# Two-layer adaptively modulated transformer with two attention mixers and gated feed-forward

A Trainium2 kernel in Tile, and a series of changes to it. Each change is traced through the code, then its result is given.

Each layer normalises and modulates the tokens, runs two attention mixers, merges and projects them with sigmoid gates, and ends in a SiLU-gated feed-forward. Outside `ada`, the `w_ada0` products of `first` and `gate_up`'s Strassen-like tiles, weights stream through `Weights`: raw tiles of tag `wf` are split into high and low float32r parts (mostly `wh`, `wl`, three slots each), and each product with a weight is a sum of three TensorE matmuls. Activations share the 34 slots of tag `u`. `gate_up` computes its first `PLAIN` tiles plainly and the others with a Strassen-like scheme whose operands are sums of weight and activation quarters. Issue order is the order of the code, helped by `defer`, which issues work when `self.pe` has advanced the clock far enough; Tile adds the semaphores.

## The inputs

The reference program's inputs, by name, type and shape:

~~~text
x: float32 [1, 512, 1024]
c: float32 [1, 1024]
ctx: float32 [1, 256, 1024]
c_ctx: float32 [1024]
w_ada: float32 [2, 1024, 6144]
b_ada: float32 [2, 6144]
norm1_g: float32 [2, 1024]
norm2_g: float32 [2, 1024]
w_in: float32 [2, 1024, 3584]
q_norm_g: float32 [2, 64]
k_norm_g: float32 [2, 64]
sink_a: float32 [2, 8]
w_proj_a: float32 [2, 512, 1024]
w_proj_b: float32 [2, 512, 1024]
w_out: float32 [2, 1024, 1024]
w_ffn_gate: float32 [2, 1024, 2816]
w_ffn_up: float32 [2, 1024, 2816]
w_ffn_down: float32 [2, 2816, 1024]
final_norm_g: float32 [1024]
~~~

## The kernel

This version passes the check below. Parts that the changes do not touch are left out, as marked.

~~~python
from collections import deque
from contextlib import ExitStack
import numpy as np
import concourse.bacc as bacc
import concourse.bass as bass
import concourse.tile as tile
from concourse import mybir
from concourse.bass_utils import run_bass_kernel_spmd
from concourse.masks import make_identity
F32 = mybir.dt.float32
F32R = mybir.dt.float32r
BF16 = mybir.dt.bfloat16
AF = mybir.ActivationFunctionType
ALU = mybir.AluOpType
AX = mybir.AxisListType
P = 128
D = 1024
KD = D // P
SEQ = 512
CTX = 256
TOK = SEQ + CTX
DEPTH = 2
HD = 64
GRID_W = 64
DFF = 2816
NF = DFF // P
GROUPS = ((0, 7), (7, 7), (14, 8))
UNITS = 34
ADA_RATE = 0.35
FAST = (True, True)
PLAIN = 2
ROPE_LATER = ((0.0, 9.0, 12.0, 5.0), (0.0, 0.0, 0.0, 6.0))
AHEAD = 7
SLOTS = 5
EPS = 1e-6
BIG = 1e30
SCALE = HD ** -0.5
C_QA, C_KA, C_VA, C_QB, C_KB, C_VB, C_GA, C_GB = 0, 512, 640, 768, 1280, 1408, 1536, 2560
SHUF = [(i + 16) % 32 for i in range(32)]
class Weights:
    def __init__(self, nc, pool, ahead):
# ... lines 42 to 44 left out
        self.done = {}
        self.at = 0
        self.aux = None
    def add(self, ap):
        self.todo.append(ap)
    def load(self, i):
        if i < len(self.todo) and i not in self.raw and i not in self.done:
            ap = self.todo[i]
            n = ap.shape[1]
            t = self.pool.tile([P, 1024], F32, name=f"wf{i}", tag="wf", bufs=3)
            self.nc.sync.dma_start(out=t[:, :n], in_=ap)
            self.raw[i] = (t, n)
    def split(self, i, engine=None, tiles=None):
        if i >= len(self.todo) or i in self.done:
            return
        self.load(i)
        t, n = self.raw.pop(i)
        hi, lo = tiles or [self.pool.tile([P, 1024], F32R, name=f"w{x}{i}", tag=f"w{x}", bufs=3) for x in "hl"]
        self.done[i] = (hi, lo)
        high = lambda: self.nc.scalar.activation(hi[:, :n], t[:, :n], AF.Copy)
        low = lambda: (engine or (self.nc.vector if self.aux is None else self.nc.gpsimd)).tensor_tensor(lo[:, :n], t[:, :n], hi[:, :n], ALU.subtract)
        if self.aux is None:
            high()
            low()
        else:
            self.aux.append((high, low))
# ... lines 71 to 76 left out
    def get(self, ahead=None):
        ahead = self.ahead if ahead is None else ahead
        i = self.at
        self.at += 1
        for j in range(ahead + 1):
            self.split(i + j)
        if ahead >= 0:
            self.load(i + ahead + 1)
        return self.done.pop(i)
def build(tc, nc, a):
    with ExitStack() as es:
        es.enter_context(tc.manual_schedule())
        cst = es.enter_context(tc.tile_pool(name="cst", bufs=1))
        up = es.enter_context(tc.tile_pool(name="up", bufs=UNITS))
        wp = es.enter_context(tc.tile_pool(name="wp", bufs=3))
        sp = es.enter_context(tc.tile_pool(name="sp", bufs=4))
        psS = es.enter_context(tc.tile_pool(name="psS", bufs=2, space=bass.MemoryType.PSUM))
        psM = es.enter_context(tc.tile_pool(name="psM", bufs=4, space=bass.MemoryType.PSUM))
        Kernel(tc, nc, a, cst, up, wp, sp, psS, psM).run()
def pe_us(n):
    return max(n / 2400 + 0.0025, 0.107)
def drain(gen):
    for _ in gen:
        pass
class Kernel:
# ... lines 102 to 114 left out
    def unit(self, s, dt=F32):
        return self.up.tile([P, TOK], dt, name=self.nm(s), tag="u")
    def extra(self, s, dt=F32):
        return self.xp.tile([P, TOK], dt, name=self.nm(s), tag="x", bufs=8)
    def bank(self, s):
        return self.psM.tile([P, 512], F32, name=self.nm(s), tag="m")
    def wide(self, s):
        return self.psS.tile([P, 1024], F32, name=self.nm(s), tag="s")
    def small(self, s, shape, bufs=4, dt=F32):
        return self.sp.tile(shape, dt, name=self.nm(s), tag=s, bufs=bufs)
    def const(self, s, shape, dt=F32):
        return self.cst.tile(shape, dt, name=s, tag=s)
    def pe(self, us):
        self.clock += us
        while self.late and self.late[0][0] <= self.clock:
            self.late.pop(0)[2]()
    def defer(self, us, fn):
        self.n += 1
        self.late.append((self.clock + us, self.n, fn))
        self.late.sort(key=lambda t: t[:2])
    def flush(self):
        while self.late:
            self.late.pop(0)[2]()
    def background(self, n=None):
        for _ in range(self.rate if n is None else n):
            for dot in self.bgload:
                dot()
            self.bgload = self.bg.popleft()() if self.bg else ()
    def split(self, src, hi, lo):
        self.nc.scalar.activation(hi, src, AF.Copy)
        self.nc.vector.tensor_tensor(lo, src, hi, ALU.subtract)
    def weight_order(self, l):
        a, W = self.a, self.W
        idx = {m: i for i, m in enumerate([0, 1, 2, 3, 4, 6, 7, 8, 9, 10] + list(range(12, 28)))}
        win = lambda m: W.add(a["w_in"][l, idx[m]])
        for m in (4, 0, 1, 2):
            win(m)
        for m in range(2):
            W.add(a["w_v"][l, m])
        for m in (3, *range(12, 20), 10, 6, 7, 8, 9, *range(20, 28)):
            win(m)
        for m in range(8):
            W.add(a["w_proj"][l, m])
        for _ in range(2):
            for m in range(8):
                W.add(a["w_out"][l, m])
        if FAST[l]:
            for f in range(2 * PLAIN):
                W.add(a["w_gu"][l, f])
        for g, (f0, fn) in enumerate(GROUPS):
            for f in range(2 * f0, 2 * (f0 + fn)):
                if not FAST[l]:
                    W.add(a["w_gu"][l, f])
            for _ in range(2 if g == len(GROUPS) - 1 else 1):
                for m in range(8):
                    W.add(a[f"w_dn{g}"][l, m])
    def run(self):
        nc, a = self.nc, self.a
# ... lines 173 to 209 left out
    def first(self, tiles, fourth):
# ... lines 211 to 218 left out
        def load(i):
            if i < len(parts):
                half, j, k = parts[i]
                raw[i] = self.ap.tile([P, 2, 512], F32, name=self.nm("wa"), tag="wa", bufs=4)
# ... lines 223 to 230 left out
        def prep_tiles():
            return [self.ap.tile([P, 1024], F32R, name=self.nm(f"wa{x}"), tag=f"wa{x}", bufs=3) for x in "hl"]
# ... lines 233 to 258 left out
        def copy(half, j):
            row = self.ap.tile([4, 512], F32, name=self.nm("row"), tag="row", bufs=1)
# ... lines 261 to 391 left out
    def ada(self, l, f, both):
        nc = self.nc
        t = self.wp.tile([P, 1024], F32, name=self.nm("wa"), tag="wf", bufs=3)
        nc.sync.dma_start(out=t, in_=self.a["w_ada"][l, f])
        def dot(s):
            junk = self.wp.tile([P, 1024], BF16, name=self.nm("junk"), tag="junk", bufs=1)
            acc = self.small("acc", [P, 1])
            nc.vector.scalar_tensor_tensor(junk, t, 1.0, self.crow[:, s, :], ALU.mult, ALU.mult, accum_out=acc)
            nc.vector.tensor_tensor(self.mod[l][s][:, f:f + 1], acc, self.bada[:, l, f:f + 1], ALU.add)
# ... lines 401 to 440 left out
    def norm_steps(self, l, j, c0, c1, rb):
# ... lines 442 to 445 left out
        t = [None] * KD
        def times(i, eng=nc.vector):
            t[i] = self.unit("t")
            eng.tensor_tensor(t[i][:, c0:c1], xt[i][:, c0:c1], rb[:, :c1 - c0], ALU.mult)
        def affine(i, eng=nc.gpsimd):
            for s, (t0, t1) in enumerate(((0, SEQ), (SEQ, TOK))):
                b0, b1 = max(c0, t0), min(c1, t1)
# ... lines 453 to 459 left out
        def high(i):
            if c0 == 0:
                hh[i], hl[i] = self.unit("hh", F32R), self.unit("hl", F32R)
            nc.scalar.activation(hh[i][:, c0:c1], t[i][:, c0:c1], AF.Copy)
        def low(i):
            nc.vector.tensor_tensor(hl[i][:, c0:c1], t[i][:, c0:c1], hh[i][:, c0:c1], ALU.subtract)
        return times, affine, high, low
    def norm(self, l, j, c0, c1, pace):
# ... lines 468 to 470 left out
        def two(r):
            times, affine, high, low = self.norm_steps(l, j, c0, c1, self.spread(r, c0, c1))
            def step(i):
                if i < KD:
                    times(i)
                    affine(i)
                if 1 <= i <= KD:
                    high(i - 1)
                if i >= 2:
                    low(i - 2)
# ... lines 481 to 492 left out
    def weight(self, ahead=None):
        w = self.W.get(ahead)
        self.background()
        return w
    def job(self, w, chunk, evac, xs=None, pre=None):
# ... lines 498 to 509 left out
        evac(ps, c0, c1)
    def dense(self, chunks, evac, xs=None):
        w = self.weight()
        for c in chunks:
            yield from self.job(w, c, evac, xs)
    def dense_first(self, tiles):
        ws = [self.weight(2 - i) for i in range(3)]
        for i in range(max(len(c) for c, _ in tiles)):
            if i:
                self.flush()
            jobs = [self.job(w, chunks[i], evac, pre=self.W.prepare if i else None) for w, (chunks, evac) in zip(ws, tiles) if i < len(chunks)]
            if i:
                for _ in range(6):
                    for job in jobs[:2]:
                        yield next(job)
            for job in jobs:
                yield from job
    def rope(self, x):
        nc = self.nc
        sw, t = self.unit("sw"), self.unit("rt")
        nc.gpsimd.tensor_tensor(t[:, :SEQ], x[:, :SEQ], self.cos, ALU.mult)
        nc.vector.stream_shuffle(sw[:, :SEQ], x[:, :SEQ], SHUF)
        nc.vector.tensor_tensor(sw[:, :SEQ], sw[:, :SEQ], self.sin, ALU.mult)
        nc.vector.tensor_tensor(x[:, :SEQ], t[:, :SEQ], sw[:, :SEQ], ALU.add)
    def head_stats(self, sq, n, r):
        st = self.bank("hst")
        for t in range(n // P):
            self.nc.tensor.matmul(st[:, 2 * t:2 * t + 2], sq[:, t * P:(t + 1) * P], self.blk, start=True, stop=True)
        self.rstd_cols(st[:, :2 * (n // P)], 2 * (n // P), HD, r)
    def q_tile(self, l, mx, m, n):
        nc = self.nc
        x = self.unit("q")
        self.Q[mx][m] = x
        sq = self.unit("qsq") if mx else None
        nt = n // P
        def evac(ps, c0, c1):
            if mx:
                nc.scalar.activation(sq[:, c0:c1], ps, AF.Square)
                nc.scalar.activation(x[:, c0:c1], ps, AF.Copy, scale=self.qkg[:, l, 0:1])
            else:
                nc.scalar.activation(x[:, c0:c1], ps, AF.Copy, scale=-SCALE)
            if c1 < n:
                return
            if mx:
                self.defer(1.5, stat)
            put_off = ROPE_LATER[mx][m]
            if put_off:
                self.defer(put_off, lambda: self.rope(x))
            else:
                self.rope(x)
        def stat():
            r = self.rq[:, m, :nt, :]
            self.head_stats(sq, n, r.rearrange("p t h -> p (t h)"))
            self.defer(3.0, scale)
        def scale():
            r = self.rq[:, m, :nt, :]
            nc.vector.tensor_scalar(r, r, SCALE, None, ALU.mult)
            nc.vector.tensor_scalar(self.nrq[:, m, :nt, :], r, -1.0, None, ALU.mult)
        return evac
    def k_tile(self, l, mx):
        nc = self.nc
        x = self.unit("k")
        sq = self.unit("ksq") if mx else None
        def evac(ps, c0, c1):
            if mx:
                nc.scalar.activation(sq[:, c0:c1], ps, AF.Square)
                nc.scalar.activation(x[:, c0:c1], ps, AF.Copy, scale=self.qkg[:, l, 1:2])
# ... lines 577 to 584 left out
        def stat():
            r = self.small("rk", [P, 12])
            self.head_stats(sq, TOK, r)
            self.defer(3.0, lambda: widen(r))
        def widen(r):
            rx = self.unit("rkx")
            nc.vector.tensor_copy(rx.rearrange("p (a d) -> p a d", d=64), r.unsqueeze(2).to_broadcast([P, 12, 64]))
            self.defer(1.6, lambda: scale(rx))
        def scale(rx):
            rb = self.wide("rkb")
            for t in range(TOK // P):
# ... lines 596 to 614 left out
    def v_tiles(self):
        nc = self.nc
        w = [self.weight(2), self.weight(1)]
        self.V = self.vp.tile([P, TOK // P, 4, P], F32R, name=self.nm("v"), tag="v")
        for t in range(TOK // P):
            ps = self.bank("v")
            ts = slice(t * P, (t + 1) * P)
            for k in range(KD):
                wh, wl = w[k // 4]
                ks = slice((k % 4) * 256, (k % 4 + 1) * 256)
                nc.tensor.matmul(ps[:, :256], self.hh[k][:, ts], wl[:, ks], start=(k == 0), stop=False)
                nc.tensor.matmul(ps[:, :256], self.hl[k][:, ts], wh[:, ks], start=False, stop=False)
                nc.tensor.matmul(ps[:, :256], self.hh[k][:, ts], wh[:, ks], start=False, stop=(k == KD - 1))
                self.pe(3 * pe_us(256))
                yield
            self.split(ps[:, :256].rearrange("p (g d) -> p g d", g=4), self.V[:, t, :, 0:64], self.V[:, t, :, 64:128])
    def keys(self, mx, n):
        if n >= 4:
            return [4, 5]
        lat = list(range(max(n - 1, 0), min(n + 1, 3) + 1)) if mx == 0 else [0, 1, 2, 3]
        return lat + [4, 5]
    def att_queries(self, u):
        nc = self.nc
        n = u["n"]
        q = self.Q[u["mx"]][u["hp"]][:, n * P:(n + 1) * P]
        st = u["q"] = self.tp.tile([P, 2 * P], F32R, name=self.nm("qs"), tag="qs", bufs=4)
        for i in range(2):
            h0, l0 = (0, 64) if i == 0 else (64, 0)
            c = slice(i * P, (i + 1) * P)
            nc.scalar.activation(st[h0:h0 + 64, c], q[h0:h0 + 64], AF.Copy)
            nc.gpsimd.tensor_tensor(st[l0:l0 + 64, c], q[h0:h0 + 64], st[h0:h0 + 64, c], ALU.subtract)
    def att_scores(self, u, i):
        nc = self.nc
        l, mx, n, hp, kt = u["l"], u["mx"], u["n"], u["hp"], u["kt"]
        kh, kl = self.K[mx][hp // 2]
        nl = (len(kt) - 2) * P
        h = 2 * hp + i
        S = self.wide("S")
        q = u["q"][:, i * P:(i + 1) * P]
        if nl:
            d = S[:, 512 - nl:512]
            s0 = slice(kt[0] * P, kt[0] * P + nl)
            nc.tensor.matmul(d, q, kl[:, s0], start=True, stop=False)
            nc.tensor.matmul(d, q, kh[:, s0], start=False, stop=True)
        d = S[:, 512:768]
        nc.tensor.matmul(d, q, kl[:, 512:768], start=True, stop=False)
        nc.tensor.matmul(d, q, kh[:, 512:768], start=False, stop=True)
        s = S[:, 512 - nl:768]
        ngm = self.small("ngm", [P, 1], 4)
        if mx == 0:
            c = l * 8 + h
            sv = s
            if n == 0:
                mk = self.mask[:, P:]
            elif n == 3:
                mk = bass.AP(self.mask.tensor, self.mask.offset, [self.mask.ap[0], [3 * P, 2], [1, 2 * P]])
                sv = s.rearrange("p (a b) -> p a b", a=2)
            elif n < 4:
                mk = self.mask
            else:
                mk = self.mask[:, 3 * P:]
            nc.vector.tensor_tensor_reduce(sv, sv, mk, 1.0, self.nsink[:, c:c + 1], ALU.add, ALU.min, ngm)
        else:
            mxc = self.small("mx", [P, 1], 4)
            nc.vector.tensor_reduce(mxc, s, AX.X, ALU.max)
            nc.vector.tensor_scalar(ngm, mxc, self.nrq[:, hp, n, i:i + 1], None, ALU.mult)
        u[i] = (s, ngm)
    def att_exp(self, u, i):
        nc = self.nc
        l, mx, n, hp = u["l"], u["mx"], u["n"], u["hp"]
        s, ngm = u[i]
        if i == 0:
            u["den"] = self.small("den", [P, 2, 2], 4)
        den = u["den"]
        pt = u["p", i] = self.unit("p")
        sc = self.rq[:, hp, n, i:i + 1] if mx else -1.0
        nc.scalar.activation(pt[:, :len(u["kt"]) * P], s, AF.Exp, bias=ngm, scale=sc, accum_out=den[:, 0, i:i + 1])
        if mx == 0:
            c = l * 8 + 2 * hp + i
            nc.scalar.activation(den[:, 1, i:i + 1], self.sink[:, c:c + 1], AF.Exp, bias=ngm)
    def att_normalise(self, u, end=False):
        nc = self.nc
        den = u["den"]
        rec = self.small("rec", [P, 2], 4)
        if u["mx"] == 0:
            nc.vector.tensor_tensor(den[:, 0, :], den[:, 0, :], den[:, 1, :], ALU.add)
        nc.vector.reciprocal(rec, den[:, 0, :])
        for i in range(2):
            pt = u["p", i][:, :len(u["kt"]) * P]
            if end and i == 0:
                nc.scalar.activation(pt, pt, AF.Copy, scale=rec[:, i:i + 1])
            else:
                nc.gpsimd.tensor_scalar(pt, pt, rec[:, i:i + 1], 1.0, ALU.mult, ALU.mult)
    def att_transpose(self, u, c):
        nc = self.nc
        if c == 0:
            u["pt"] = [self.pp.tile([P, 6, 256], F32R, name=self.nm("pt"), tag="pt", bufs=4) for _ in range(2)]
        j0 = 2 * c
        jn = min(2, len(u["kt"]) - j0)
        if jn <= 0:
            return None
        ps = self.bank("pt")
        for j in range(jn):
            for i in range(2):
                o = (2 * j + i) * P
                nc.tensor.transpose(ps[:, o:o + P], u["p", i][:, (j0 + j) * P:(j0 + j + 1) * P], self.ident)
        dst = [t[:, j0:j0 + jn, :].rearrange("p a b -> p (a b)") for t in u["pt"]]
        return ps[:, :jn * 256], dst
    def att_values(self, u):
# ... lines 724 to 730 left out
    def att_bottom(self, u):
        u["bot"] = self.tp.tile([64, 256], F32, name=self.nm("bot"), tag="bot", bufs=2)
# ... lines 733 to 739 left out
    def attention(self, units, tail=()):
        nc = self.nc
        N = len(units)
# ... lines 743 to 745 left out
        for i in range(N + 4):
            credit += ADA_RATE
            a, t, v, y = at(i), at(i - 2), at(i - 3), at(i - 4)
            def high(r):
                if r:
                    nc.scalar.activation(r[1][0], r[0], AF.Copy)
            def low(r):
                if r:
                    nc.vector.tensor_tensor(r[1][1], r[0], r[1][0], ALU.subtract)
            b = at(i - 1)
            if y:
                self.att_sum(y)
            if b:
                self.att_exp(b, 1)
            if a:
                self.att_scores(a, 0)
            if b:
                self.att_normalise(b, i == N)
            yield i
            r = self.att_transpose(t, 0) if t else None
            high(r)
            low(r)
            yield i
            r = self.att_transpose(t, 1) if t else None
            high(r)
            if self.W.aux:
                aux = list(self.W.aux.popleft())
            elif credit >= 1:
                credit -= 1
                aux = list(self.bgload)
                self.bgload = self.bg.popleft()() if self.bg else ()
            if aux:
                aux.pop(0)()
            if i >= N:
                cut = 0 if i == N else 2 if i < N + 3 else 3
                now, tail = tail[:cut], tail[cut:]
                for act, _ in now:
                    act()
            yield i
            low(r)
            if a:
                self.att_exp(a, 0)
# ... lines 788 to 804 left out
    def load_gates(self, m, n):
        if m < 8:
            self.gate[m] = [self.unit("ga"), self.unit("gb")]
            for b in range(2):
                self.nc.sync.dma_start(out=self.gate[m][b][:, :n], in_=self.xg[8 * b + m][:, :n])
# ... lines 810 to 814 left out
    def branch(self, Y, b, i):
        y = self.Q[b][i]
        Y[b][i] = []
        def act():
            hi, lo = self.unit("yh", F32R), self.unit("yl", F32R)
            Y[b][i] += [hi, lo]
            self.nc.scalar.activation(hi[:, :self.n_tok], y[:, :self.n_tok], AF.Copy)
# ... lines 822 to 824 left out
        return act, dve
    def units_of(self, l, mx, nb):
        return [{"l": l, "mx": mx, "n": n, "hp": hp, "kt": self.keys(mx, n)} for hp in range(4) for n in ((0, 4, 1, 2, 5, 3) if nb == 6 else range(nb))]
    def mix(self, units, fill, us, share, rest=0.0, tail=()):
        N = len(units)
# ... lines 830 to 854 left out
        for high, low in aux:
            high()
            low()
    def gates(self, base, n, chunks):
        nc = self.nc
        for m in range(8):
            t = self.unit("g")
            def evac(ps, c0, c1, t=t, m=m):
                nc.scalar.activation(t[:, c0:c1], ps, AF.Copy)
                if c1 == n:
                    nc.scalar.dma_start(out=self.xg[base + m][:, :n], in_=t[:, :n])
            yield from self.dense(chunks, evac)
# ... lines 867 to 869 left out
    def layer(self, l):
        with self.tc.tile_pool(name="tp", bufs=1, reuse_waits="tile") as self.tp:
            self.cos, self.sin, self.mask = (self.tp.tile([P, n], F32, name=self.nm(s), tag=s) for s, n in (("cos", SEQ), ("sin", SEQ), ("mask", 5 * P)))
            if l:
                self.load_tables()
            Y = self.mixers(l)
            self.cos = self.sin = self.mask = None
        self.rest(l, Y)
    def mixers(self, l):
# ... lines 879 to 888 left out
        self.K = [None, None]
        start = [(kchunks, self.k_tile(l, 0)), (halves, self.q_tile(l, 0, 0, n)), (halves, self.q_tile(l, 0, 1, n))]
        if l == 0:
            with tc.tile_pool(name="ap", bufs=3) as self.ap:
                self.first(start, (chunks, self.q_tile(l, 0, 2, n)))
            nc.sync.dma_start(out=self.crow, in_=self.a["crow"].to_broadcast([P, 2, D]))
            nc.scalar.activation(self.crow, self.crow, AF.Silu)
            nc.vector.tensor_scalar(self.nsink, self.sink, -1.0, None, ALU.mult)
            for f in list(range(16, 24)) + list(range(32, 40)) + list(range(24, 32)):
                self.bg.append(lambda f=f: self.ada(l, f, not last))
        else:
            drain(self.dense_first(start))
            drain(self.dense(chunks, self.q_tile(l, 0, 2, n)))
        self.xt = None
        with tc.tile_pool(name="vp", bufs=1) as self.vp, tc.tile_pool(name="pp", bufs=4) as self.pp:
            self.rate = 1
            self.rate = 0
            drain(self.v_tiles())
            self.rate = 1
            units = self.units_of(l, 0, nb)
            for u in units[:2]:
                self.att_queries(u)
            drain(self.dense(chunks, self.q_tile(l, 0, 3, n)))
            nc.scalar.activation(self.small("warm", [P, 1], 1), self.eps, AF.Exp)
            self.rate = 0
            fill = self.gates(0, n, chunks)
            self.mix(units, fill, gus, 0.6)
            drain(fill)
            self.rate = 1
            self.K[0] = None
            self.rq = self.small("rq", [P, 4, 6, 2], 1)
            self.nrq = self.small("nrq", [P, 4, 6, 2], 1)
            drain(self.dense(kchunks, self.k_tile(l, 1)))
            units = self.units_of(l, 1, nb)
            for m in range(4):
                if m == 3:
                    for u in units[:2]:
                        self.att_queries(u)
                drain(self.dense(chunks, self.q_tile(l, 1, m, n)))
            self.rate = 0
            fill = self.gates(8, n, chunks)
            Y = [[None] * 4, [None] * 4]
# ... lines 931 to 940 left out
    def rest(self, l, Y):
# ... lines 942 to 948 left out
        with ExitStack() as es:
            self.xp = es.enter_context(tc.tile_pool(name="xp", bufs=1, reuse_waits="tile"))
            tq = ExitStack()
            if fast:
                self.tq = tq.enter_context(tc.tile_pool(name="tq", bufs=1, side="right", reuse_waits="tile"))
# ... lines 954 to 956 left out
            if not fast:
                self.feed(l, last, n, chunks, halves, streams)
        if fast:
            with tc.tile_pool(name="xa", bufs=1, reuse_waits="tile") as self.xa:
                self.gate_up(l, last, n, tq)
            with tc.tile_pool(name="xp", bufs=1, reuse_waits="tile") as self.xp:
                self.down(l, last, n, chunks, halves, streams)
    def merge(self, n, halves, Y):
        nc = self.nc
        gate = self.gate
        mt = []
        for m in range(8):
            self.load_gates(m + 1, n)
            self.rate = int(m > 0)
            wh, wl = self.weight()
            hi, lo = self.unit("mh", F32R), self.extra("ml", F32R)
            g = gate[m]
            for h, (c0, c1) in enumerate(halves):
                cs = slice(c0, c1)
                for b in range(2):
                    ps = self.bank("pr")[:, :c1 - c0]
                    for k in range(4):
                        self.pe(self.mm3(ps, (wh[:, b * 512:], wl[:, b * 512:]), Y[b][k], k, c0, c1, k == 0, k == 3))
                    nc.vector.tensor_tensor(g[b][:, cs], g[b][:, cs], ps, ALU.mult)
                nc.gpsimd.tensor_tensor(g[0][:, cs], g[0][:, cs], g[1][:, cs], ALU.add)
                if h == 0:
                    self.sigmoid(m + 1, n)
                self.defer(1.2, lambda g=g, hi=hi, lo=lo, cs=cs: self.split(g[0][:, cs], hi[:, cs], lo[:, cs]))
            mt.append((hi, lo))
        self.gate = None
        return mt
    def residual(self, l, streams, ps, x, c0, c1, gate):
        for s, t0, t1 in streams:
            b0, b1 = max(c0, t0), min(c1, t1)
            if b1 > b0:
                self.nc.vector.scalar_tensor_tensor(x[:, b0:b1], ps[:, b0 - c0:b1 - c0], self.mod[l][s][:, gate:gate + 1],
                                                    x[:, b0:b1], ALU.mult, ALU.add)
    def project(self, l, last, n, halves, streams, mt):
        nc = self.nc
        self.xt = []
        def load_x(m):
            if m < 8:
                x = self.unit("x")
                src = self.a["x"][m] if l == 0 else self.xs[m][:, :n]
                nc.sync.dma_start(out=x[:, :n], in_=src)
                self.xt.append(x)
        load_x(0)
        load_x(1)
        for i, c in enumerate(halves):
            for m in range(8):
                if i == 0:
                    load_x(m + 2)
                def evac(ps, c0, c1, m=m):
                    self.residual(l, streams, ps, self.xt[m], c0, c1, 16 + m)
                    self.defer(0.2, lambda: self.square(m, c0, c1))
                drain(self.dense([c], evac, mt))
            if i == 0:
                self.background(len(self.bg) + 1)
                for s in range(1 if last else 2):
                    self.ada_scale(l, 1, s)
            if FAST[l]:
                if i == 0:
                    self.norm_half(l, n, *c)
            else:
                self.norm(l, 1, *c, 0.5 if i else 2.0)
        self.rate = 0
    def ada_tiles(self):
        for ll, f, both in [(0, f, True) for f in range(40, 48)] + [(1, f, f < 16) for f in (*range(16), *range(16, 24), *range(32, 40), *range(24, 32), *range(40, 48))]:
            self.bg.append(lambda ll=ll, f=f, both=both: self.ada(ll, f, both))
    def feed(self, l, last, n, chunks, halves, streams):
        nc = self.nc
        if not last:
# ... lines 1029 to 1050 left out
        if last:
            self.flush()
    def down_group(self, l, last, chunks, halves, streams, end, act, step=lambda m: None):
        nc = self.nc
        if end and not last:
# ... lines 1056 to 1075 left out
    def high(self, op, j, x, hw):
        self.H[op][j] = self.up.tile([P, TOK], F32R, name=self.nm("H"), tag="u")
        self.nc.scalar.activation(self.H[op][j][:, :hw], x, AF.Copy)
    def low(self, op, j, x, hw, eng=None):
        (eng or self.nc.vector).tensor_tensor(self.H[op][j][:, hw:2 * hw], x, self.H[op][j][:, :hw], ALU.subtract)
# ... lines 1081 to 1090 left out
    def norm_half(self, l, n, c0, c1):
# ... lines 1092 to 1098 left out
        def two(r):
            rb = self.spread(r, c0, c1)
            def step(i):
                if i < KD:
                    t[i] = self.tq.tile([P, hw], F32, name=self.nm("t"), tag="t", bufs=15)
                    nc.vector.tensor_tensor(t[i], self.xt[i][:, c0:c1], rb[:, :hw], ALU.mult)
                    self.modulated(l, i, t[i], c0, c1, nc.gpsimd)
                if 1 <= i <= KD:
                    self.high("21" if i > 4 else "11", (i - 1) % 4, t[i - 1], hw)
                if i >= 2:
                    self.low("21" if i > 5 else "11", (i - 2) % 4, t[i - 2], hw)
# ... lines 1110 to 1112 left out
    def gate_up(self, l, last, n, tq):
# ... lines 1114 to 1119 left out
        S = [{} for _ in range(NF)]
# ... lines 1121 to 1128 left out
        def op2(pool, n, tag, bufs):
            return tuple(pool.tile([P, n], F32R, name=self.nm(tag + x), tag=tag + x, bufs=bufs) for x in "hl")
        def load_g(f):
            if f < NF:
                S[f]["G"] = self.wp.tile([P, 1024], F32, name=self.nm("rawG"), tag="wf", bufs=3)
                nc.sync.dma_start(out=S[f]["G"], in_=self.a["w_gu"][l, 2 * f])
        def load_u(f):
            if f < NF:
                S[f]["U"] = self.xa.tile([P, 1024], F32, name=self.nm("rawU"), tag="rawU", bufs=2)
# ... lines 1138 to 1142 left out
        def new_24(f):
            S[f]["S24"] = op2(self.wp, 1024, "w", 3) if f % 2 else op2(self.xa, 1024, "v", 1)
        def new_13(f):
            S[f]["S13"] = op2(self.xa, 1024, "s", 1)
        def new_a22(f):
            S[f]["A22"] = op2(self.xa, 512, "z", 1)
        def prep_g(f):
            if f < NF:
                S[f]["A1"] = op2(self.wp, 1024, "w", 3)
                self.split(S[f]["G"], *S[f]["A1"])
        def prep_s(f):
            if f < NF:
                s = S[f]["S"] = self.xa.tile([P, 1024], F32, name=self.nm("S"), tag="S", bufs=1)
                G, U = S[f]["G"], S[f]["U"]
                nc.vector.scalar_tensor_tensor(s[:, :512], U[:, :512], -1.0, U[:, 512:], ALU.mult, ALU.subtract)
                nc.vector.tensor_tensor(s[:, 512:], G[:, :512], U[:, :512], ALU.add)
        def prep_s2(f):
            if f < NF:
                G, s = S[f]["G"], S[f]["S"]
                nc.gpsimd.tensor_tensor(G[:, :512], G[:, :512], s[:, :512], ALU.subtract)
                nc.gpsimd.tensor_tensor(G[:, 512:], G[:, 512:], G[:, :512], ALU.add)
        def prep_13(f):
            if f < NF:
                new_13(f)
                self.split(S[f]["S"], *S[f]["S13"])
        def prep_24(f):
            if f < NF:
                new_24(f)
                self.split(S[f]["G"], *S[f]["S24"])
        def prep_a22(f):
            new_a22(f)
            self.split(S[f]["U"][:, 512:], *S[f]["A22"])
            load_u(f + 2)
# ... lines 1176 to 1180 left out
        def q5(f):
            prod(S[f]["a"], S[f]["S13"], 0, "T1", False)
        def p1(f):
            S[f]["a"] = self.wide("a")[:, :hw]
            prod(S[f]["a"], S[f]["A1"], 0, "11", True)
        def p2(f):
            S[f]["b"] = self.bank("b")[:, :hw]
            prod(S[f]["b"], S[f]["A1"], 512, "21", True)
# ... lines 1189 to 1192 left out
        def ev_s1(f):
            S[f]["s"] = self.unit("s")
            nc.scalar.activation(S[f]["s"][:, lo_], S[f]["a"], AF.Copy)
        def ev_c11(f):
            s = S[f]["s"][:, lo_]
            nc.vector.tensor_tensor(s, S[f]["b"], s, ALU.add)
        def ev_sum(f, cs):
            if cs is lo_:
                S[f]["t"] = self.unit("t")
            nc.scalar.activation(S[f]["t"][:, cs], S[f]["a"], AF.Copy)
        def ev_diff(f, cs):
            t = S[f]["t"][:, cs]
            nc.vector.tensor_tensor(t, S[f]["d"], t, ALU.subtract)
        def silu1(f):
            s = S[f]["s"][:, lo_]
            nc.scalar.activation(s, s, AF.Silu)
        def ev_c12(f):
            nc.scalar.activation(S[f]["s"][:, hi_], S[f]["a"], AF.Silu)
        def ev_act(f):
            s = S[f]["s"][:, :n]
            nc.vector.tensor_tensor(s, s, S[f]["t"][:, :n], ALU.mult)
        def store(f):
            nc.sync.dma_start(out=self.acts[f][:, :n], in_=S[f]["s"][:, :n])
            S[f] = None
        c0, c1 = hw, n
        t, tt = [None] * KD, []
        def plain(i, half, ws, ps=None):
            ps = self.bank("d")[:, :hw]
            for k in range(KD):
                x = H[("11", "12", "21", "22")[half + k // 4 * 2]][k % 4]
                wh, wl = ws
                ks = slice(k * P, (k + 1) * P)
                nc.tensor.matmul(ps, wl[:, ks], x[:, lo_], start=k == 0, stop=False)
                nc.tensor.matmul(ps, wh[:, ks], x[:, hi_], start=False, stop=False)
                nc.tensor.matmul(ps, wh[:, ks], x[:, lo_], start=False, stop=k == KD - 1)
                self.pe(3 * pe_us(hw))
                yield
            f = i // 2
            cs = hi_ if half else lo_
            if i % 2 == 0:
                if not half:
                    S[f]["s"] = self.unit("s")
                evs.append(lambda: nc.scalar.activation(S[f]["s"][:, cs], ps, AF.Silu))
            else:
                evs.append(lambda: nc.vector.tensor_tensor(S[f]["s"][:, cs], S[f]["s"][:, cs], ps, ALU.mult))
        evs = deque()
        def times(i, eng):
            t[i] = (self.tq.tile([P, hw], F32, name=self.nm("t"), tag="t", bufs=15) if i < KD - 1 else self.unit("t"))[:, :hw]
            nc.vector.tensor_tensor(t[i], xt[i][:, c0:c1], rb[:, :hw], ALU.mult)
            self.modulated(l, i, t[i], c0, c1, eng)
        def spill(i):
            nc.sync.dma_start(out=self.xs[i][:, :n], in_=xt[i][:, :n])
            xt[i] = None
        J = range(4)
# ... lines 1247 to 1255 left out
        drain(g)
        evs.popleft()()
        rb = self.spread(r, c0, c1)
        g = plain(1, 0, w[1])
        for k in range(KD + 2):
            if k < KD:
                times(k, (nc.gpsimd, nc.scalar)[k % 2])
            if 1 <= k <= KD:
                self.high("12" if k <= 4 else "22", (k - 1) % 4, t[k - 1], hw)
            if k >= 2:
                self.low("12" if k < 6 else "22", (k - 2) % 4, t[k - 2], hw)
            if k == 2:
                drain(g)
            if k == 5:
                evs.popleft()()
                drain(plain(2, 0, w[2]))
                new_13(PLAIN)
                self.W.split(self.W.at, tiles=S[PLAIN]["S13"])
            if k == 9:
                evs.popleft()()
        jobs = [plain(i, 1, w[i]) for i in range(2)]
        for k in range(KD + 1):
            for g in jobs:
                next(g, None)
        drain(plain(2, 1, w[2]))
        for j in J:
            nc.vector.tensor_tensor(t[j], t[j], t[j + 4], ALU.subtract)
            nc.vector.tensor_tensor(t0[j], t[j], t0[j], ALU.subtract)
            if j % 2 == 0:
                u = self.unit("t1")
                tt.extend((u[:, lo_], u[:, hi_]))
            nc.vector.tensor_tensor(tt[j], t0[j], t[j + 4], ALU.add)
            self.high("T2", j, t0[j], hw)
            if j:
                self.low("T2", j - 1, t0[j - 1], hw)
        self.low("T2", 3, t0[3], hw)
        for i in range(KD):
            spill(i)
        evs.popleft()()
        evs.popleft()()
        store(0)
        load_g(PLAIN + 1)
        prep_s(PLAIN)
        prep_g(PLAIN)
        prep_s2(PLAIN)
        for j in J:
            nc.vector.tensor_tensor(t0[j + 4], t0[j + 4], t0[j], ALU.add)
            self.high("T3", j, t[j], hw)
            self.low("T3", j, t[j], hw)
        evs.popleft()()
        w3 = self.W.get(-1)
        drain(plain(3, 0, w3))
        for j in J:
            self.high("T1", j, tt[j], hw)
            self.low("T1", j, tt[j], hw)
        evs.popleft()()
        drain(plain(3, 1, w3))
        w = w3 = None
        H["12"] = None
        p1(PLAIN)
        prep_24(PLAIN)
        prep_13(PLAIN)
        evs.popleft()()
        store(1)
        ev_s1(PLAIN)
        p2(PLAIN)
        for j in J:
            self.high("T4", j, t0[j + 4], hw)
            self.low("T4", j, t0[j + 4], hw)
        ev_c11(PLAIN)
        load_g(PLAIN + 2)
        tq.close()
        with self.tc.tile_pool(name="pa", bufs=1, side="right", reuse_waits="tile") as pa:
            raw = {}
            def prefetch(i):
                raw[i] = pa.tile([P, TOK], F32, name=self.nm("ar"), tag="ar", bufs=SLOTS)
                nc.sync.dma_start(out=raw[i][:, :n], in_=self.acts[i][:, :n])
            def act(i):
                hi, lo = self.unit("ah", F32R), self.unit("al", F32R)
                self.split(raw[i][:, :n], hi[:, :n], lo[:, :n])
                self.act.append((hi, lo))
            self.act = []
            for f in range(PLAIN, NF):
                end = f == NF - 1
                nf = f + 1
                bg = not last and PLAIN + 2 <= f and not end
                q6(f)
                if end:
                    act(0)
                    prefetch(SLOTS)
                prep_s(nf)
                if f > PLAIN:
                    silu1(f)
                    ev_diff(f - 1, lo_)
                prep_g(nf)
                prep_s2(nf)
                r7(f)
                ev_sum(f, lo_)
                if f > PLAIN:
                    ev_act(f - 1)
                else:
                    silu1(f)
                prep_a22(f)
                if end:
                    act(1)
                    prefetch(SLOTS + 1)
                q5(f)
                self.background(int(bg))
                if nf < NF:
                    p1(nf)
                else:
                    H["11"] = None
                ev_sum(f, hi_)
                ev_diff(f, hi_)
                prep_13(nf)
                if end:
                    self.W.prepare()
                    act(2)
                p3(f)
                if nf < NF:
                    ev_s1(nf)
                    prep_24(nf)
                    p2(nf)
                ev_c12(f)
                if end:
# ... lines 1381 to 1402 left out
    def down(self, l, last, n, chunks, halves, streams):
        nc = self.nc
        raw = {}
        def load(f):
            if f < NF:
                raw[f] = self.xp.tile([P, TOK], F32, name=self.nm("ar"), tag="x", bufs=18)
                nc.sync.dma_start(out=raw[f][:, :n], in_=self.acts[f][:, :n])
        def ready(f):
            if f < NF:
                hi = self.unit("ah", F32R)
                lo = self.unit("al", F32R) if f < GROUPS[0][1] else self.xp.tile([P, TOK], F32R, name=self.nm("al"), tag="x", bufs=18)
# ... lines 1414 to 1418 left out
        def load_x():
            m = len(self.xt)
            if m < 8:
                x = self.unit("x")
                nc.sync.dma_start(out=x[:, :n], in_=self.xs[m][:, :n])
                self.xt.append(x)
# ... lines 1425 to 1430 left out
        for g, (f0, fn) in enumerate(GROUPS):
            act, self.act = self.act[:fn], []
            def step(m):
                load_x()
                f = f0 + fn + m
                if g + 1 < len(GROUPS) and m < GROUPS[g + 1][1]:
                    load(f + 2)
                    ready(f)
                if not last and m % 2:
                    self.defer(2.2, lambda: self.background(1))
            self.down_group(l, last, chunks, halves, streams, g == len(GROUPS) - 1, act, step)
        self.rate = 0
        if last:
            self.flush()
    def final(self, c0, c1, end):
        nc = self.nc
        n = c1 - c0
# ... lines 1448 to 1471 left out
def _rope_tables():
    rows = SEQ // GRID_W
    row = np.repeat(np.arange(rows, dtype=np.float32), GRID_W)
    col = np.tile(np.arange(GRID_W, dtype=np.float32), rows)
# ... lines 1476 to 1483 left out
def _tiles(w):
    K, M = w.shape
    return w.reshape(K // P, P, M // P, P).transpose(2, 1, 0, 3).reshape(M // P, P, K)
def kernel(x, c, ctx, c_ctx, w_ada, b_ada, norm1_g, norm2_g, w_in, q_norm_g, k_norm_g, sink_a,
# ... lines 1488 to 1500 left out
    L = range(DEPTH)
# ... lines 1502 to 1524 left out
    aps = {k: nc.dram_tensor(k, v.shape, mybir.dt.from_np(v.dtype), kind="ExternalInput").ap() for k, v in arrays.items()}
    aps["out"] = nc.dram_tensor("out", (KD, P, SEQ), F32, kind="ExternalOutput").ap()
# ... lines 1527 to 1534 left out
~~~

## The check

Each version is built for the chip and then run in the instruction-level simulator with its race detector on. The run must end, and the outputs must be finite and agree with the reference within bounds. A version can fail by a data race (a PSUM bank conflict among them), a semaphore race, a deadlock, NaN or inf, wrong values, a read of memory that it has not written, or a refusal by the build. The simulator fills memory that was never written with NaN and refuses most reads of bytes that still belong to an earlier tile. Tile gives a tile its slot at its first write; tiles of one tag take their slots in the order in which the code first writes them, while other ready work may be reordered; a deadlock over slots is found when the kernel is built.

## Change 1, to the kernel above

~~~diff
--- before.py
+++ after.py
@@ -525,12 +525,23 @@
             for job in jobs:
                 yield from job
     def rope(self, x):
-        nc = self.nc
-        sw, t = self.unit("sw"), self.unit("rt")
-        nc.gpsimd.tensor_tensor(t[:, :SEQ], x[:, :SEQ], self.cos, ALU.mult)
-        nc.vector.stream_shuffle(sw[:, :SEQ], x[:, :SEQ], SHUF)
-        nc.vector.tensor_tensor(sw[:, :SEQ], sw[:, :SEQ], self.sin, ALU.mult)
-        nc.vector.tensor_tensor(x[:, :SEQ], t[:, :SEQ], sw[:, :SEQ], ALU.add)
+        for step in self.rope_steps(x):
+            step()
+    def rope_steps(self, x):
+        nc = self.nc
+        r = []
+        def shuffle():
+            r.extend((self.unit("sw"), self.unit("rt")))
+            sw, t = r
+            nc.gpsimd.tensor_tensor(t[:, :SEQ], x[:, :SEQ], self.cos, ALU.mult)
+            nc.vector.stream_shuffle(sw[:, :SEQ], x[:, :SEQ], SHUF)
+        def times():
+            sw = r[0]
+            nc.vector.tensor_tensor(sw[:, :SEQ], sw[:, :SEQ], self.sin, ALU.mult)
+        def add():
+            sw, t = r
+            nc.vector.tensor_tensor(x[:, :SEQ], t[:, :SEQ], sw[:, :SEQ], ALU.add)
+        return shuffle, times, add
     def head_stats(self, sq, n, r):
         st = self.bank("hst")
         for t in range(n // P):
@@ -553,10 +564,11 @@
             if mx:
                 self.defer(1.5, stat)
             put_off = ROPE_LATER[mx][m]
-            if put_off:
-                self.defer(put_off, lambda: self.rope(x))
-            else:
-                self.rope(x)
+            for i, step in enumerate(self.rope_steps(x)):
+                if put_off:
+                    self.defer(put_off + 1.5 * i, step)
+                else:
+                    step()
         def stat():
             r = self.rq[:, m, :nt, :]
             self.head_stats(sq, n, r.rearrange("p t h -> p (t h)"))
@@ -692,7 +704,7 @@
         if mx == 0:
             c = l * 8 + 2 * hp + i
             nc.scalar.activation(den[:, 1, i:i + 1], self.sink[:, c:c + 1], AF.Exp, bias=ngm)
-    def att_normalise(self, u, end=False):
+    def att_normalise(self, u):
         nc = self.nc
         den = u["den"]
         rec = self.small("rec", [P, 2], 4)
@@ -701,10 +713,7 @@
         nc.vector.reciprocal(rec, den[:, 0, :])
         for i in range(2):
             pt = u["p", i][:, :len(u["kt"]) * P]
-            if end and i == 0:
-                nc.scalar.activation(pt, pt, AF.Copy, scale=rec[:, i:i + 1])
-            else:
-                nc.gpsimd.tensor_scalar(pt, pt, rec[:, i:i + 1], 1.0, ALU.mult, ALU.mult)
+            nc.gpsimd.tensor_scalar(pt, pt, rec[:, i:i + 1], 1.0, ALU.mult, ALU.mult)
     def att_transpose(self, u, c):
         nc = self.nc
         if c == 0:
@@ -760,7 +769,7 @@
             if a:
                 self.att_scores(a, 0)
             if b:
-                self.att_normalise(b, i == N)
+                self.att_normalise(b)
             yield i
             r = self.att_transpose(t, 0) if t else None
             high(r)
@@ -1314,10 +1323,10 @@
         H["12"] = None
         p1(PLAIN)
         prep_24(PLAIN)
-        prep_13(PLAIN)
         evs.popleft()()
         store(1)
         ev_s1(PLAIN)
+        prep_13(PLAIN)
         p2(PLAIN)
         for j in J:
             self.high("T4", j, t0[j + 4], hw)
~~~

The change splits `rope` into three steps that `q_tile` can defer 1.5 apart, runs all of `att_normalise`'s scaling on `nc.gpsimd`, and issues `prep_13(PLAIN)` after `ev_s1(PLAIN)`. Two things are to be checked: whether each deferred `add` is issued before `att_queries` reads that `self.Q` tile, and whether `sw` and `rt`, held across steps, leave enough `u` slots for tiles first written in between.

Tile 0 of each mixer has offset 0.0, so its steps run inside `evac`, and `units[:2]` read only tile 0. Tile 3 of mixer B gets its `add` at 9.0. In layer 0 the gate fill is 8 tiles of 7.8 us for 24 units, about 2.6 a unit on average, and tile 3 is read from unit 18 on. The order holds.

`shuffle` first writes `sw` and `rt`; `add`, their last reader, comes 3.0 of clock later, more than one unit. In mixer B, 16 `hh`/`hl`, 8 `self.Q` tiles and two `kh`, `kl` pairs hold 28 of 34 slots. One `g`, `sw`, `rt`, both `p` of unit 0 and the first of unit 1 fill the rest.

`att_exp(b, 1)` of unit 1 needs a 35th. It blocks `nc.scalar`, a strict FIFO, and `g`'s store behind it. `nc.vector.reciprocal(rec, den[:, 0, :])` needs its `accum_out`, and `add` queues behind that. Unit 0's remaining transposes stand behind a new `self.wide("S")`; both `psS` slots await this exp and the next. The circle closes.

Verdict: it deadlocks.

Result: the version deadlocked.

~~~text
DeadlockException: Deadlock detected!
Tile wa_720_3638 (needed by I-3639, InstDMACopy from kernel.py::395) is waiting for a slot of tag 'wf' of pool 'wp' (bufs=3); all of that tag's slots are held by wa_656_3330, wf23_3410, wf24_3556.
Tile p_694_3523 (needed by I-3524, InstActivation from kernel.py::703) is waiting for a slot of tag 'u' of pool 'up' (bufs=34); all of that tag's slots are held by g_669_3407, hh_102_505, hh_105_531, hh_107_537, hh_109_543, hh_65_327, hh_80_382, hh_89_439, hh_97_469, hl_103_506, hl_106_532, hl_108_538, hl_110_544, hl_66_328, hl_81_383, hl_90_440, hl_98_470, kh_626_3174, kh_628_3176, kl_627_3175, kl_629_3177, p_675_3446, p_681_3479, p_689_3503, q_13_132, q_143_922, q_14_133, q_15_137, q_592_3007, q_614_3112, q_633_3214, q_650_3314, rt_687_3499, sw_686_3498.
[cut]
~~~

## Change 2, to the kernel above

~~~diff
--- before.py
+++ after.py
@@ -29,7 +29,7 @@
 ADA_RATE = 0.35
 FAST = (True, True)
 PLAIN = 2
-ROPE_LATER = ((0.0, 9.0, 12.0, 5.0), (0.0, 0.0, 0.0, 6.0))
+ROPE_LATER = ((0.0, 6.0, 9.0, 6.0), (0.0, 0.0, 0.0, 0.0))
 AHEAD = 7
 SLOTS = 5
 EPS = 1e-6
@@ -147,7 +147,7 @@
         a, W = self.a, self.W
         idx = {m: i for i, m in enumerate([0, 1, 2, 3, 4, 6, 7, 8, 9, 10] + list(range(12, 28)))}
         win = lambda m: W.add(a["w_in"][l, idx[m]])
-        for m in (4, 0, 1, 2):
+        for m in (4, 0, 1, 2, 3):
             win(m)
         for m in range(2):
             W.add(a["w_v"][l, m])
@@ -525,12 +525,23 @@
             for job in jobs:
                 yield from job
     def rope(self, x):
-        nc = self.nc
-        sw, t = self.unit("sw"), self.unit("rt")
-        nc.gpsimd.tensor_tensor(t[:, :SEQ], x[:, :SEQ], self.cos, ALU.mult)
-        nc.vector.stream_shuffle(sw[:, :SEQ], x[:, :SEQ], SHUF)
-        nc.vector.tensor_tensor(sw[:, :SEQ], sw[:, :SEQ], self.sin, ALU.mult)
-        nc.vector.tensor_tensor(x[:, :SEQ], t[:, :SEQ], sw[:, :SEQ], ALU.add)
+        for step in self.rope_steps(x):
+            step()
+    def rope_steps(self, x):
+        nc = self.nc
+        r = []
+        def shuffle():
+            r.extend((self.unit("sw"), self.unit("rt")))
+            sw, t = r
+            nc.gpsimd.tensor_tensor(t[:, :SEQ], x[:, :SEQ], self.cos, ALU.mult)
+            nc.vector.stream_shuffle(sw[:, :SEQ], x[:, :SEQ], SHUF)
+        def times():
+            sw = r[0]
+            nc.vector.tensor_tensor(sw[:, :SEQ], sw[:, :SEQ], self.sin, ALU.mult)
+        def add():
+            sw, t = r
+            nc.vector.tensor_tensor(x[:, :SEQ], t[:, :SEQ], sw[:, :SEQ], ALU.add)
+        return shuffle, times, add
     def head_stats(self, sq, n, r):
         st = self.bank("hst")
         for t in range(n // P):
@@ -553,10 +564,11 @@
             if mx:
                 self.defer(1.5, stat)
             put_off = ROPE_LATER[mx][m]
-            if put_off:
-                self.defer(put_off, lambda: self.rope(x))
-            else:
-                self.rope(x)
+            for i, step in enumerate(self.rope_steps(x)):
+                if put_off:
+                    self.defer(put_off + 1.5 * i, step)
+                else:
+                    step()
         def stat():
             r = self.rq[:, m, :nt, :]
             self.head_stats(sq, n, r.rearrange("p t h -> p (t h)"))
@@ -692,7 +704,7 @@
         if mx == 0:
             c = l * 8 + 2 * hp + i
             nc.scalar.activation(den[:, 1, i:i + 1], self.sink[:, c:c + 1], AF.Exp, bias=ngm)
-    def att_normalise(self, u, end=False):
+    def att_normalise(self, u):
         nc = self.nc
         den = u["den"]
         rec = self.small("rec", [P, 2], 4)
@@ -701,10 +713,7 @@
         nc.vector.reciprocal(rec, den[:, 0, :])
         for i in range(2):
             pt = u["p", i][:, :len(u["kt"]) * P]
-            if end and i == 0:
-                nc.scalar.activation(pt, pt, AF.Copy, scale=rec[:, i:i + 1])
-            else:
-                nc.gpsimd.tensor_scalar(pt, pt, rec[:, i:i + 1], 1.0, ALU.mult, ALU.mult)
+            nc.gpsimd.tensor_scalar(pt, pt, rec[:, i:i + 1], 1.0, ALU.mult, ALU.mult)
     def att_transpose(self, u, c):
         nc = self.nc
         if c == 0:
@@ -760,7 +769,7 @@
             if a:
                 self.att_scores(a, 0)
             if b:
-                self.att_normalise(b, i == N)
+                self.att_normalise(b)
             yield i
             r = self.att_transpose(t, 0) if t else None
             high(r)
@@ -1314,10 +1323,10 @@
         H["12"] = None
         p1(PLAIN)
         prep_24(PLAIN)
-        prep_13(PLAIN)
         evs.popleft()()
         store(1)
         ev_s1(PLAIN)
+        prep_13(PLAIN)
         p2(PLAIN)
         for j in J:
             self.high("T4", j, t0[j + 4], hw)
~~~

The change alters `ROPE_LATER`, adds tile 3 to the first list in `weight_order`, splits `rope` into deferrable steps, and moves `att_normalise`'s scaling and `prep_13(PLAIN)`. Two things are to be checked: whether the order of `W.add` calls matches the order in which `dense_first`, `v_tiles` and `dense` take weights, and whether each rope `add` is issued before `att_queries` reads its `self.Q` tile.

The first list now holds `(4, 0, 1, 2, 3)` and the second still starts with 3, so `weight_order` adds 29 tiles for the 28 that `mixers` takes. `v_tiles` still runs before `q_tile(l, 0, 3, n)` and takes tile 3 as its first weight. From there each take is served one entry too early in the list.

Mixer B's offsets are all 0.0. In mixer A the adds of tiles 1 and 2 fall at 9.0 and 12.0, inside the 15.7 us of `v_tiles`; tile 3 is read only in the last quarter of the units. The ropes hold.

`split` writes `lo[:, :n]` with `n = ap.shape[1]`: 7 * 128 = 896 columns for `w_dn0` and `w_dn1`, 1024 for all others. Before `w_dn2` the layer takes 28 + 8 + 16 + 4 + 8 + 8 = 72 tiles. Take 73 receives the last `w_dn1` tile, yet its job reads eight blocks. Columns 896 to 1023 of that `wl` slot still belong to a 1024-wide `op2` tile of `gate_up`. Earlier takes read no wider than they received.

Verdict: it reads memory that it has not written, or goes out of bounds.

Result: the version read memory that it had not written, or went out of bounds.

~~~text
RuntimeError: Attempt to read data for sbuf tensor wl72_10926 (id: 1700) accessed memory that's potentially conflicting with
  - wl_1813_9715 (line 1139, 
~~~

## Change 3, to the kernel above

This one passes the check and is taken as given; some later changes start from it.

~~~diff
--- before.py
+++ after.py
@@ -29,7 +29,7 @@
 ADA_RATE = 0.35
 FAST = (True, True)
 PLAIN = 2
-ROPE_LATER = ((0.0, 9.0, 12.0, 5.0), (0.0, 0.0, 0.0, 6.0))
+ROPE_LATER = ((0.0, 6.0, 9.0, 6.0), (0.0, 0.0, 0.0, 0.0))
 AHEAD = 7
 SLOTS = 5
 EPS = 1e-6
@@ -147,11 +147,11 @@
         a, W = self.a, self.W
         idx = {m: i for i, m in enumerate([0, 1, 2, 3, 4, 6, 7, 8, 9, 10] + list(range(12, 28)))}
         win = lambda m: W.add(a["w_in"][l, idx[m]])
-        for m in (4, 0, 1, 2):
+        for m in (4, 0, 1, 2, 3):
             win(m)
         for m in range(2):
             W.add(a["w_v"][l, m])
-        for m in (3, *range(12, 20), 10, 6, 7, 8, 9, *range(20, 28)):
+        for m in (*range(12, 20), 10, 6, 7, 8, 9, *range(20, 28)):
             win(m)
         for m in range(8):
             W.add(a["w_proj"][l, m])
@@ -692,7 +692,7 @@
         if mx == 0:
             c = l * 8 + 2 * hp + i
             nc.scalar.activation(den[:, 1, i:i + 1], self.sink[:, c:c + 1], AF.Exp, bias=ngm)
-    def att_normalise(self, u, end=False):
+    def att_normalise(self, u):
         nc = self.nc
         den = u["den"]
         rec = self.small("rec", [P, 2], 4)
@@ -701,10 +701,7 @@
         nc.vector.reciprocal(rec, den[:, 0, :])
         for i in range(2):
             pt = u["p", i][:, :len(u["kt"]) * P]
-            if end and i == 0:
-                nc.scalar.activation(pt, pt, AF.Copy, scale=rec[:, i:i + 1])
-            else:
-                nc.gpsimd.tensor_scalar(pt, pt, rec[:, i:i + 1], 1.0, ALU.mult, ALU.mult)
+            nc.gpsimd.tensor_scalar(pt, pt, rec[:, i:i + 1], 1.0, ALU.mult, ALU.mult)
     def att_transpose(self, u, c):
         nc = self.nc
         if c == 0:
@@ -760,7 +757,7 @@
             if a:
                 self.att_scores(a, 0)
             if b:
-                self.att_normalise(b, i == N)
+                self.att_normalise(b)
             yield i
             r = self.att_transpose(t, 0) if t else None
             high(r)
@@ -902,15 +899,13 @@
         self.xt = None
         with tc.tile_pool(name="vp", bufs=1) as self.vp, tc.tile_pool(name="pp", bufs=4) as self.pp:
             self.rate = 1
+            drain(self.dense(chunks, self.q_tile(l, 0, 3, n)))
             self.rate = 0
-            drain(self.v_tiles())
-            self.rate = 1
             units = self.units_of(l, 0, nb)
             for u in units[:2]:
                 self.att_queries(u)
-            drain(self.dense(chunks, self.q_tile(l, 0, 3, n)))
+            drain(self.v_tiles())
             nc.scalar.activation(self.small("warm", [P, 1], 1), self.eps, AF.Exp)
-            self.rate = 0
             fill = self.gates(0, n, chunks)
             self.mix(units, fill, gus, 0.6)
             drain(fill)
@@ -1278,13 +1273,12 @@
             for g in jobs:
                 next(g, None)
         drain(plain(2, 1, w[2]))
+        prep_s(PLAIN)
+        prep_g(PLAIN)
+        prep_s2(PLAIN)
         for j in J:
             nc.vector.tensor_tensor(t[j], t[j], t[j + 4], ALU.subtract)
             nc.vector.tensor_tensor(t0[j], t[j], t0[j], ALU.subtract)
-            if j % 2 == 0:
-                u = self.unit("t1")
-                tt.extend((u[:, lo_], u[:, hi_]))
-            nc.vector.tensor_tensor(tt[j], t0[j], t[j + 4], ALU.add)
             self.high("T2", j, t0[j], hw)
             if j:
                 self.low("T2", j - 1, t0[j - 1], hw)
@@ -1295,17 +1289,17 @@
         evs.popleft()()
         store(0)
         load_g(PLAIN + 1)
-        prep_s(PLAIN)
-        prep_g(PLAIN)
-        prep_s2(PLAIN)
         for j in J:
-            nc.vector.tensor_tensor(t0[j + 4], t0[j + 4], t0[j], ALU.add)
             self.high("T3", j, t[j], hw)
             self.low("T3", j, t[j], hw)
         evs.popleft()()
         w3 = self.W.get(-1)
         drain(plain(3, 0, w3))
         for j in J:
+            if j % 2 == 0:
+                u = self.unit("t1")
+                tt.extend((u[:, lo_], u[:, hi_]))
+            nc.vector.tensor_tensor(tt[j], t0[j], t[j + 4], ALU.add)
             self.high("T1", j, tt[j], hw)
             self.low("T1", j, tt[j], hw)
         evs.popleft()()
@@ -1314,12 +1308,13 @@
         H["12"] = None
         p1(PLAIN)
         prep_24(PLAIN)
-        prep_13(PLAIN)
         evs.popleft()()
         store(1)
         ev_s1(PLAIN)
+        prep_13(PLAIN)
         p2(PLAIN)
         for j in J:
+            nc.vector.tensor_tensor(t0[j + 4], t0[j + 4], t0[j], ALU.add)
             self.high("T4", j, t0[j + 4], hw)
             self.low("T4", j, t0[j + 4], hw)
         ev_c11(PLAIN)
~~~

## Change 4, on top of change 3

~~~diff
--- before.py
+++ after.py
@@ -1279,6 +1279,10 @@
         for j in J:
             nc.vector.tensor_tensor(t[j], t[j], t[j + 4], ALU.subtract)
             nc.vector.tensor_tensor(t0[j], t[j], t0[j], ALU.subtract)
+            if j % 2 == 0:
+                u = self.unit("t1")
+                tt.extend((u[:, lo_], u[:, hi_]))
+            nc.gpsimd.tensor_tensor(tt[j], t0[j], t[j + 4], ALU.add)
             self.high("T2", j, t0[j], hw)
             if j:
                 self.low("T2", j - 1, t0[j - 1], hw)
@@ -1287,9 +1291,14 @@
             spill(i)
         evs.popleft()()
         evs.popleft()()
+        self.W.split(self.W.at)
         store(0)
         load_g(PLAIN + 1)
+        prep_s(PLAIN)
+        prep_g(PLAIN)
+        prep_s2(PLAIN)
         for j in J:
+            nc.gpsimd.tensor_tensor(t0[j + 4], t0[j + 4], t0[j], ALU.add)
             self.high("T3", j, t[j], hw)
             self.low("T3", j, t[j], hw)
         evs.popleft()()
~~~

The change adds GpSimd sums into `tt[j]` and `t0[j + 4]`, a `self.W.split(self.W.at)`, and calls of `prep_s`, `prep_g` and `prep_s2` after `load_g(PLAIN + 1)`. Two things are to be checked: whether `S[PLAIN]["G"]` holds the operand each preparation call expects when it reads it, and whether `t0[j + 4]` holds the intended sum when `high("T4", ...)` reads it.

Write the halves of the raw tiles as G1, G2, U1, U2. The version it starts from already calls `prep_s(PLAIN)`, `prep_g(PLAIN)` and `prep_s2(PLAIN)` after `drain(plain(2, 1, w[2]))`. That splits the raw `G` into `A1`, then overwrites `G` in place with G1+U1+U2 and G1+G2+U1+U2. The added calls run the three again without a reload. `load_g(PLAIN + 1)` fills `S[PLAIN + 1]`, another tile. The second `prep_g` splits the overwritten `G` into a new `A1`, and the second `prep_s2` leaves G1+2U1+2U2 in the first half. `p1`, `p2`, `prep_24` and `prep_13` all use wrong operands.

`t0[j + 4]` gets `t0[j]` in the `T3` loop on `nc.gpsimd`, and again in the `T4` loop on `nc.vector`. `high("T4", ...)` therefore copies the old `t0[j + 4]` plus twice `t0[j]`.

The other additions are harmless: `tt[j]` is written twice with one value, and `self.W.split(self.W.at)` returns because that index is in `self.done`. Both faults give finite numbers and stop nothing, so wrong values reach the outputs.

Verdict: it gives wrong values.

Result: the version gave wrong values.

~~~text
output 0 (1, 512, 1024): relative error 9.340e-01 (under 2e-2 is asked for); farthest at (0, 192, 372): 14.572653770446777 for -12.409334182739258
~~~

## Change 5, on top of change 3

~~~diff
--- before.py
+++ after.py
@@ -26,7 +26,7 @@
 NF = DFF // P
 GROUPS = ((0, 7), (7, 7), (14, 8))
 UNITS = 34
-ADA_RATE = 0.35
+ADA_RATE = 0.2
 FAST = (True, True)
 PLAIN = 2
 ROPE_LATER = ((0.0, 6.0, 9.0, 6.0), (0.0, 0.0, 0.0, 0.0))
@@ -140,6 +140,10 @@
             for dot in self.bgload:
                 dot()
             self.bgload = self.bg.popleft()() if self.bg else ()
+    def spread_background(self):
+        for i, dot in enumerate(self.bgload):
+            self.defer(1.0 + 4.0 * i, dot)
+        self.bgload = self.bg.popleft()() if self.bg else ()
     def split(self, src, hi, lo):
         self.nc.scalar.activation(hi, src, AF.Copy)
         self.nc.vector.tensor_tensor(lo, src, hi, ALU.subtract)
@@ -962,7 +966,8 @@
         mt = []
         for m in range(8):
             self.load_gates(m + 1, n)
-            self.rate = int(m > 0)
+            self.rate = 0
+            self.spread_background()
             wh, wl = self.weight()
             hi, lo = self.unit("mh", F32R), self.extra("ml", F32R)
             g = gate[m]
@@ -1264,8 +1269,6 @@
             if k == 5:
                 evs.popleft()()
                 drain(plain(2, 0, w[2]))
-                new_13(PLAIN)
-                self.W.split(self.W.at, tiles=S[PLAIN]["S13"])
             if k == 9:
                 evs.popleft()()
         jobs = [plain(i, 1, w[i]) for i in range(2)]
@@ -1273,12 +1276,13 @@
             for g in jobs:
                 next(g, None)
         drain(plain(2, 1, w[2]))
-        prep_s(PLAIN)
-        prep_g(PLAIN)
-        prep_s2(PLAIN)
         for j in J:
             nc.vector.tensor_tensor(t[j], t[j], t[j + 4], ALU.subtract)
             nc.vector.tensor_tensor(t0[j], t[j], t0[j], ALU.subtract)
+            if j % 2 == 0:
+                u = self.unit("t1")
+                tt.extend((u[:, lo_], u[:, hi_]))
+            nc.gpsimd.tensor_tensor(tt[j], t0[j], t[j + 4], ALU.add)
             self.high("T2", j, t0[j], hw)
             if j:
                 self.low("T2", j - 1, t0[j - 1], hw)
@@ -1287,19 +1291,20 @@
             spill(i)
         evs.popleft()()
         evs.popleft()()
+        self.W.split(self.W.at)
         store(0)
         load_g(PLAIN + 1)
+        prep_s(PLAIN)
+        prep_g(PLAIN)
+        prep_s2(PLAIN)
         for j in J:
+            nc.gpsimd.tensor_tensor(t0[j + 4], t0[j + 4], t0[j], ALU.add)
             self.high("T3", j, t[j], hw)
             self.low("T3", j, t[j], hw)
         evs.popleft()()
         w3 = self.W.get(-1)
         drain(plain(3, 0, w3))
         for j in J:
-            if j % 2 == 0:
-                u = self.unit("t1")
-                tt.extend((u[:, lo_], u[:, hi_]))
-            nc.vector.tensor_tensor(tt[j], t0[j], t[j + 4], ALU.add)
             self.high("T1", j, tt[j], hw)
             self.low("T1", j, tt[j], hw)
         evs.popleft()()
@@ -1308,13 +1313,12 @@
         H["12"] = None
         p1(PLAIN)
         prep_24(PLAIN)
+        prep_13(PLAIN)
         evs.popleft()()
         store(1)
         ev_s1(PLAIN)
-        prep_13(PLAIN)
         p2(PLAIN)
         for j in J:
-            nc.vector.tensor_tensor(t0[j + 4], t0[j + 4], t0[j], ALU.add)
             self.high("T4", j, t0[j + 4], hw)
             self.low("T4", j, t0[j + 4], hw)
         ev_c11(PLAIN)
@@ -1339,8 +1343,8 @@
                     act(0)
                     prefetch(SLOTS)
                 prep_s(nf)
+                silu1(f)
                 if f > PLAIN:
-                    silu1(f)
                     ev_diff(f - 1, lo_)
                 prep_g(nf)
                 prep_s2(nf)
@@ -1348,8 +1352,6 @@
                 ev_sum(f, lo_)
                 if f > PLAIN:
                     ev_act(f - 1)
-                else:
-                    silu1(f)
                 prep_a22(f)
                 if end:
                     act(1)
~~~

The change lowers `ADA_RATE`, defers `merge`'s background dots through `spread_background`, and rearranges `gate_up`, with `w3` split into ordinary weight tiles. Two things are to be checked: whether every `self.mod` column is written before `residual` or `ada_scale` reads it, and whether `w3` and `A1` of `PLAIN` obtain `wh` and `wl` slots without waiting on work queued behind them.

In layer 0 `self.bg` starts with columns 16 to 23. Six weights of `mixers` are taken at rate 1 and `merge` calls `spread_background` eight times: 14 calls, and the ninth at the latest issues column 23's dots. Dots from `spread_background` are deferred 1.0 and 5.0, while a `merge` tile has 48 matmuls, 7.8 us, so all precede `residual`. For layer 1, `ada_tiles` puts those columns at entries 25 to 32; 25 calls in `gate_up`, 48 in `down` and 14 in `mixers` and `merge` make 87. `self.background(len(self.bg) + 1)` issues all that is left before `ada_scale(l, 1, s)`.

`w[0]` to `w[2]` hold the three `wh` and `wl` slots. Their last matmuls, through `drain(plain(2, 1, w[2]))`, are issued before `self.W.split(self.W.at)` and `prep_g(PLAIN)`. The three `bank("d")` tiles of the second halves fit in four slots, so those matmuls wait on nothing later. `w3` and `A1` take two freed slots.

Each `prep_` call for `PLAIN` and each sum into `t0[j + 4]` stands once, and `silu1(f)` runs once for every `f`.

Verdict: it passes the check.

Result: the version passed the check.

## Change 6, on top of change 3

~~~diff
--- before.py
+++ after.py
@@ -1348,13 +1348,13 @@
                 ev_sum(f, lo_)
                 if f > PLAIN:
                     ev_act(f - 1)
-                else:
-                    silu1(f)
                 prep_a22(f)
+                prep_s(nf)
                 if end:
                     act(1)
                     prefetch(SLOTS + 1)
                 q5(f)
+                prep_s2(nf)
                 self.background(int(bg))
                 if nf < NF:
                     p1(nf)
~~~

The change removes the `else` branch calling `silu1(f)` in the `gate_up` loop and adds calls of `prep_s(nf)` after `prep_a22(f)` and `prep_s2(nf)` after `q5(f)`. Two things are to be checked: whether `S[f]["s"][:, lo_]` has passed through `silu1` before `ev_act` for every `f`, and whether `S[nf]["G"]` and `S[nf]["S"]` hold the intended operands when `prep_24` and `prep_13` split them.

Before the loop, `ev_c11(PLAIN)` leaves the low half of `S[PLAIN]["s"]` as a plain sum. Inside the loop `silu1(f)` stands under `if f > PLAIN:`, and the removed `else` was the call for `f == PLAIN`. `ev_c12` covers only `hi_`. At `f` = 3, `ev_act(f - 1)` multiplies a low half that never passed through SiLU, so tile 2 is wrong.

Write the raw halves as G1, G2, U1, U2. `prep_s(nf)`, `prep_g(nf)`, `prep_s2(nf)` at the top of the iteration leave `S` as -U1-U2 and G1+U1, and `G` as G1+U1+U2 and G1+G2+U1+U2, which is what `prep_13` and `prep_24` are to split. The added `prep_s(nf)` reads that overwritten `G`, so the second half of `S` becomes G1+2U1+U2. The added `prep_s2(nf)` turns `G` into G1+2U1+2U2 and 2G1+G2+3U1+3U2.

`prep_13(nf)` and `prep_24(nf)` come after both, so all 19 tiles from 3 to 21 multiply wrong weights. Those of tile 3 are issued in iteration 2, before tile 2's `ev_act`; neither fault stops the run, and both spoil the outputs.

Verdict: it gives wrong values.

Result: the version gave wrong values.

~~~text
output 0 (1, 512, 1024): relative error 9.321e-01 (under 2e-2 is asked for); farthest at (0, 307, 460): 22.184646606445312 for -8.364821434020996
~~~

## Change 7, on top of change 5

~~~diff
--- before.py
+++ after.py
@@ -155,7 +155,7 @@
             win(m)
         for m in range(2):
             W.add(a["w_v"][l, m])
-        for m in (*range(12, 20), 10, 6, 7, 8, 9, *range(20, 28)):
+        for m in (3, *range(12, 20), 10, 6, 7, 8, 9, *range(20, 28)):
             win(m)
         for m in range(8):
             W.add(a["w_proj"][l, m])
@@ -554,13 +554,9 @@
                 nc.scalar.activation(x[:, c0:c1], ps, AF.Copy, scale=-SCALE)
             if c1 < n:
                 return
+            self.rope(x)
             if mx:
                 self.defer(1.5, stat)
-            put_off = ROPE_LATER[mx][m]
-            if put_off:
-                self.defer(put_off, lambda: self.rope(x))
-            else:
-                self.rope(x)
         def stat():
             r = self.rq[:, m, :nt, :]
             self.head_stats(sq, n, r.rearrange("p t h -> p (t h)"))
@@ -994,6 +990,7 @@
     def project(self, l, last, n, halves, streams, mt):
         nc = self.nc
         self.xt = []
+        self.rate = 1
         def load_x(m):
             if m < 8:
                 x = self.unit("x")
~~~

The change puts tile 3 in the second list of `weight_order`, calls `rope` directly in `q_tile`, and sets `self.rate = 1` in `project`. Two things are to be checked: whether the order of `W.add` calls matches the order in which `dense_first`, `dense` and `v_tiles` take weights, and whether background dots in `project` write each `self.mod` column before `residual` or `ada_scale` reads it.

The first list holds `(4, 0, 1, 2, 3)`, and the second now starts with 3 again. `weight_order` so adds 29 tiles before `w_proj`, while `mixers` takes 28: five, two in `v_tiles`, then 21. The first seven agree. The first gate tile then receives tile 3 instead of 12, and each later take of the layer is served the entry before its own.

In `project`, `self.rate = 1` adds `background` calls that pop `self.bg` in its order. In layer 0 columns 16 to 23 head the list, and by the end of the 14 calls of `mixers` and `merge` their dots are issued. `self.background(len(self.bg) + 1)` empties the rest before `ada_scale`. That place holds.

The shift breaks where widths differ. `split` writes `lo[:, :n]`, 7 * 128 = 896 columns for `w_dn0` and `w_dn1` and 1024 for the others. Before `w_dn2` come 28 + 8 + 16 + 4 + 8 + 8 = 72 takes, so take 73 gets the last `w_dn1` tile and reads eight blocks. Columns 896 to 1023 of its `wl` slot were last written by a 1024-wide `op2` tile of `gate_up`.

Verdict: it reads memory that it has not written, or goes out of bounds.

Result: the version read memory that it had not written, or went out of bounds.

~~~text
RuntimeError: Attempt to read data for sbuf tensor wl72_10926 (id: 1700) accessed memory that's potentially conflicting with
  - wl_1818_9715 (line 1127, 
~~~
